# A change to a kernel

A Trainium2 kernel in raw Bass. Each change is traced through the code before it is run; then its result is given, and at the end why.

## The inputs

From the reference program:

~~~python
D_MODEL = 2048
BATCH = 1
SEQ = 256
DEPTH = 2
DEC_BATCH = 8
DEC_SEQ = 4
PAST_LEN = 2048
PAGE_SIZE = 128
HEAD_DIM = 128
H_A = 4
H_B = 4
H_C = 8
D_A = H_A * HEAD_DIM
D_B = H_B * HEAD_DIM
D_C = H_C * HEAD_DIM
D_MIX = D_A + D_B + D_C
D_FF = 4 * D_MODEL
CONV_W = 4
CHUNK = 64
ROPE_BASE = 10000.0
GATE_SOFTCAP = 15.0
NORM_EPS = 1e-6
IN_SPLITS = (D_A, D_A, D_A, D_A, H_A, H_A, D_B, D_B, D_B, D_B, D_C, D_C, D_C, D_C, H_C, H_C)
N_IN = 4 * D_A + 2 * H_A + 4 * D_B + 4 * D_C + 2 * H_C
kernel_name = 'hybrid_mlstm_retention_gdn_decoder_step'
_drawn_inputs = setup_inputs
def setup_inputs(seed: int = 0) -> dict:
    key = jax.random.key(seed)
    ks = jax.random.split(key, 24)
    f32 = jnp.float32
    nrm = lambda k, shape, s: jax.random.normal(k, shape, f32) * s
    gain = lambda k, n: 1.0 + 0.02 * jax.random.normal(k, (DEPTH, n), f32)
    dt = jnp.exp(jax.random.uniform(ks[20], (DEPTH, H_C), f32, math.log(1e-3), math.log(1e-1)))
    gate_bias = jnp.concatenate([
        -1.0 + 0.1 * jax.random.normal(ks[21], (DEPTH, H_A), f32),
        jnp.linspace(3.0, 6.0, H_A, dtype=f32)[None, :] + 0.1 * jax.random.normal(ks[22], (DEPTH, H_A), f32)], axis=-1)
    return {
        'x_prompt': nrm(ks[0], (BATCH, SEQ, D_MODEL), 1.0),
        'x_sample': nrm(ks[1], (DEC_BATCH, DEC_SEQ, D_MODEL), 1.0),
        'state_mlstm_C': nrm(ks[2], (DEPTH, DEC_BATCH, H_A, HEAD_DIM, HEAD_DIM), 0.3),
        'state_mlstm_n': nrm(ks[3], (DEPTH, DEC_BATCH, H_A, HEAD_DIM), 0.3),
        'state_mlstm_m': nrm(ks[4], (DEPTH, DEC_BATCH, H_A), 0.5),
        'state_ret_S': nrm(ks[5], (DEPTH, DEC_BATCH, H_B, HEAD_DIM, HEAD_DIM), 0.5),
        'state_gdn_S': nrm(ks[6], (DEPTH, DEC_BATCH, H_C, HEAD_DIM, HEAD_DIM), 0.1),
        'state_gdn_conv': nrm(ks[7], (DEPTH, DEC_BATCH, CONV_W - 1, 3 * D_C), 1.0),
        'norm_mix_pre': gain(ks[8], D_MODEL),
        'norm_mix_post': gain(ks[9], D_MODEL),
        'norm_mlp_pre': gain(ks[10], D_MODEL),
        'norm_mlp_post': gain(ks[11], D_MODEL),
        'w_in': nrm(ks[12], (DEPTH, D_MODEL, N_IN), D_MODEL ** -0.5),
        'mlstm_gate_bias': gate_bias,
        'gdn_conv_w': nrm(ks[13], (DEPTH, CONV_W, 3 * D_C), CONV_W ** -0.5),
        'gdn_A_log': jnp.log(jax.random.uniform(ks[14], (DEPTH, H_C), f32, 1.0, 16.0)),
        'gdn_dt_bias': dt + jnp.log(-jnp.expm1(-dt)),
        'norm_mlstm': gain(ks[15], D_A),
        'norm_ret': gain(ks[16], D_B),
        'norm_gdn': gain(ks[17], HEAD_DIM),
        'w_out': nrm(ks[18], (DEPTH, D_MIX, D_MODEL), D_MIX ** -0.5),
        'w_up': nrm(ks[19], (DEPTH, D_MODEL, D_FF), D_MODEL ** -0.5),
        'w_down': nrm(ks[23], (DEPTH, D_FF, D_MODEL), D_FF ** -0.5),
    }
def setup_inputs(seed=0):
    import zlib
    import numpy as np
    out = dict(_drawn_inputs(seed))
    spreads = {}
    factors = {'norm_mlp_pre': 2.786,
     'norm_mlp_post': 3.193,
     'norm_mlstm': 28.154,
     'norm_ret': 25.849,
     'norm_gdn': 20.699,
     'norm_mix_post': 2.853}
    for name, (base, spread) in spreads.items():
        noise = np.random.default_rng([zlib.crc32(name.encode()), seed]).standard_normal(out[name].shape)
        drawn = base * np.exp(spread * noise) if base else spread * noise
        out[name] = __import__('jax').numpy.asarray(drawn.astype(out[name].dtype))
    for name, factor in factors.items():
        out[name] = (out[name] * factor).astype(out[name].dtype)
    return out
~~~

## The kernel

This version passes the check below. Parts that the changes do not touch are left out, as marked.

~~~python
from contextlib import ExitStack
import numpy as np
import concourse.bass as bass
from concourse import mybir
F32 = mybir.dt.float32
F32R = mybir.dt.float32r
ACT = mybir.ActivationFunctionType
ALU = mybir.AluOpType
DEPTH = 2
D_MODEL = 2048
D_FF = 4 * D_MODEL
HD = 128
SEQ = 256
NB = 8
DS = 4
NS = NB * DS
T = SEQ + NS
TILES = ((0, 128, 128), (128, 256, 128), (256, 288, 32))
NC_ = D_MODEL // HD
H_C, H_B, H_A = 8, 4, 4
HEADS = H_C + H_B + H_A
SCALE = HD ** -0.5
# ... lines 23 to 29 left out
LEVELS = 5
# ... lines 31 to 34 left out
CB_N = CB_P + NB * (DS + CONVW - 1)
CO = CB_N - (CONVW - 1)
EXT_P = SEQ + 1
EXT = EXT_P + NB * (DS + 1)
AUX_GAIN, AUX_TAP, AUX_STATE = 0, 1, 16
# ... lines 40 to 46 stand in the diff
LAST_SLOTS = {0: 0, 1: 1, 2: 2, 3: 3, 4: 4, 5: 5, 8: 6, 10: 6}
def shape_constants():
# ... lines 49 to 65 left out
    pair = np.zeros((HD, 2), f)
# ... lines 67 to 75 left out
    for h in range(H_B):
        dist = t[None, :] - i[:, None]
        dmat[:, h, :SEQ] = np.where(dist >= 0, np.exp(np.maximum(dist, 0) * lg[h]), 0.0)
        ds = np.arange(NS)[None, :] - np.arange(NS)[:, None]
# ... lines 80 to 98 left out
def build(nc, d):
    with ExitStack() as ctx:
        def sb(name, shape, dt=F32):
            return ctx.enter_context(nc.sbuf_tensor(name, shape, dt))
        sems = {}
        def sem(name):
            if name not in sems:
                sems[name] = ctx.enter_context(nc.semaphore(name))
            return sems[name]
        X = sb("X", [128, NC_, T])
        Y = sb("Y", [128, NC_, T])
# ... lines 110 to 113 left out
        WL = [sb(f"WL{i}", [128, NC_, HD], F32R) for i in range(2)]
# ... lines 115 to 117 left out
        ONES = sb("ONES", [128, HD])
        S, RS = sb("S", [128, T]), sb("RS", [128, T])
        EPSC = sb("EPSC", [128, 1])
# ... lines 121 to 125 left out
        Z = [sb(f"Z{i}", [128, 4, T]) for i in range(2)]
        AUX = [sb(f"AUX{i}", [128, AUXW]) for i in range(2)]
        BC = [sb(f"BC{i}", [128, BCW]) for i in range(2)]
        SIN = sb("SIN", [128, NB, HD])
# ... lines 130 to 145 left out
        XT = scratch([128, T])
        Q2 = scratch([128, T])
        RS4 = scratch([128, HD])
        scratch([128, 64])
        TR = scratch([128, 4, HD])
        V_ = scratch([128, 3, HD])
# ... lines 152 to 154 left out
        DX = scratch([128, T])
        QK2 = scratch([128, 2, T])
        assert ybase[0] <= NC_ * T
        KS4, VS4 = XT[:, 0:HD], XT[:, HD:2 * HD]
        NX, NX_S = DX, Y[:].rearrange("p c t -> p (c t)")[:, dx_at + SEQ:dx_at + SEQ + HD]
        CB = sb("CB", [128, 3, CB_N])
        CB0 = CB[:, :, 0:CONVW - 1]
        AE = sb("AE", [128, 6, CO])
        ACC, EE = AE[:, 0:3], AE[:, 3:6]
        QKG = sb("QKG", [128, 2, T])
        AM = sb("AM", [128, T])
        SC = sb("SC", [128, 416])
        PMS = sb("PMS", [128, T + HD])
        PM, S1 = PMS[:, 0:T], PMS[:, T:T + HD]
        XM, XM_S = PM, PMS[:, SEQ:SEQ + HD]
        RHS = sb("RHS", [128, 2, HD])
        SMALLS = sb("SMALLS", [128, HD])
        SMALL = SMALLS[:, 0:2 * NS].rearrange("p (a b) -> p a b", b=NS)
        SQH, LG, GATE = [sb(n, [128, T]) for n in ("SQH", "LG", "GATE")]
# ... lines 174 to 179 stand in the diff
        ZG, GE, GT, GU = SC[:, 0:T], PM, DX, QKG[:, 0]
        ROWA, ROWB = Z[1][:, 3], yf[:, 1568:1568 + T]
        AR, EM, IR = [Z[1][0:H_A, j] for j in range(3)]
        EXTF, EXTI, EXTM = [yf[0:H_A, j:j + EXT] for j in (2048, 2848, 2848 + EXT)]
        F0, MC = QKG[0:H_A, 1], AM[0:H_A, :]
        UPE = [ACC[:, 0, 0:T], ACC[:, 1, 0:T]]
        UPT = [EE[:, 0, 0:T], EE[:, 1, 0:T]]
        PU = [ctx.enter_context(nc.psum_tensor(f"PU{i}", [128, 512], F32)) for i in range(2)]
        PABCD = ctx.enter_context(nc.psum_tensor("PABCD", [128, 4, 512], F32))
        PE_ = ctx.enter_context(nc.psum_tensor("PE_", [128, 512], F32))
        PF = ctx.enter_context(nc.psum_tensor("PF", [128, 512], F32))
        PA, PB, PC, PD = [PABCD[:, i] for i in range(4)]
# ... lines 192 to 252 left out
        def aux_count(kind, x):
            n, nk, hk, par, pair = x
# ... lines 255 to 260 left out
        def _(sp):
            def load(c, unit):
                k = slice(4 * c, 4 * c + 4)
                src = d["w"][unit, :, k] if isinstance(unit, int) else d["w"][bass.ds(unit, 1), :, k].rearrange("a p k m -> p (a k) m")
# ... lines 265 to 303 left out
                pool.wait_ge(sem("state_in"), 16 * (n + 1))
# ... lines 305 to 322 left out
                pool.dma_start(d["bc"][l * HEADS + H_C:l * HEADS + H_C + H_B], d["k_rows"]).then_inc(sem("ret_rows_out"), 16)
# ... lines 324 to 361 left out
        def _(pe):
            def mm(out, lhsT, rhs, start=True, stop=True):
                return nc.tensor.matmul(out, lhsT, rhs, start=start, stop=stop, skip_group_check=True)
            def turn(out, in_):
                return nc.tensor.transpose(out, in_, IDENT)
            def unit_part(Q, t, kind, l, x):
# ... lines 368 to 373 left out
                for k in (2 * kk, 2 * kk + 1):
# ... lines 375 to 383 left out
                    last = mm(PU[s % 2][:, 0:T], WL[s % 2][:, k], hi[:, k], False, k == NC_ - 1)
                if kk == 7:
                    last.then_inc(sem("unit_done"), 1)
            def norm_sum(e, c, slot, first=False, last=False):
                pe.wait_ge(sem("squares"), NC_ * e + c + 1)
                mm(PC[:, 0:T], ONES[:], SQ[:, slot], first, last).then_inc(sem("squares_summed"), 1)
# ... lines 390 to 401 stand in the diff
                    pe.wait_ge(*gate("weights", l))
# ... lines 403 to 422 left out
            def linear_head(step, kind, x):
                n, nk, hk, par, pair = x
                mls = kind == "mls"
# ... lines 426 to 429 left out
                    pe.wait_ge(sem("head_done"), n + 1)
                if step == 0 and not mls:
                    pe.wait_ge(sem("z_ready"), 4 * n + 4)
# ... lines 433 to 435 left out
                if step == 2:
                    if mls:
                        pe.wait_ge(sem("z_ready"), 4 * n + 4)
# ... lines 439 to 441 left out
                    pe.wait_ge(sem("k_spread"), n + 1)
                    pe.wait_ge(sem(f"{kind}_v_spread"), nk + 1)
                    for dst, src, spread in ((PA, k, KS4), (PB, v, VS4)):
                        for j in range(2):
                            turn(dst[:, j * HD:(j + 1) * HD], src[:, j * HD:(j + 1) * HD])
                        last = turn(dst[:, SEQ:SEQ + HD], spread)
                    last.then_inc(sem("kv_turned"), 1)
# ... lines 449 to 455 left out
                    pe.wait_ge(sem("state_in"), 16 * (n + 1))
# ... lines 457 to 461 left out
                    i.then_inc(sem("state_read"), 1)
# ... lines 463 to 487 left out
                pe.wait_ge(sem("head_squares"), n + 1)
# ... lines 489 to 496 left out
            def gdn_front(t, x):
                n, nk, hk, par, pair = x
                for c, slot in ((0, 20), (1, 24)):
                    if t == slot:
# ... lines 501 to 503 left out
                        mm(PE_[:, 0:T], ONES[:], EE[:, c, 0:T]).then_inc(sem("gdn_sums"), 1)
            def gdn_head(t, x):
                n, nk, hk, par, pair = x
# ... lines 507 to 523 stand in the diff
                        i = mm(PC[:, a:b], kt, k[:, a:b])
                    i.then_inc(sem("gdn_kk"), 1)
                    pe.wait_ge(sem("head_done"), n + 1)
# ... lines 527 to 532 stand in the diff
                        i = turn(PD[:, j * HD:(j + 1) * HD], src)
                    i.then_inc(sem("gdn_root_turned"), 1)
                if t == ROOT_SLOT + 1:
# ... lines 536 to 538 left out
                    i.then_inc(sem("gdn_root_square"), 1)
                if t == ROOT_SLOT + 2:
# ... lines 541 to 552 stand in the diff
                        else:
                            pe.wait_ge(sem("gdn_inverse"), LEVELS * nk + lev)
# ... lines 555 to 591 stand in the diff
                    pe.wait_ge(sem("gdn_probs"), 2 * (nk + 1))
                    mm(PF[:, 0:HD], U_[:, 0], SC[:, 0:HD], False, False)
                    mm(PF[:, HD:SEQ], S1, QKG[:, 0, HD:SEQ], False, False)
# ... lines 595 to 603 stand in the diff
                if kind == "gdn":
                    gdn_head(t, x)
                elif kind in ("ret", "mls"):
                    for step, slot in (LAST_SLOTS if last else LINEAR_SLOTS).items():
# ... lines 608 to 611 left out
            def quad(Q, kind, l, x, front=None, last_head=None):
                for t in range(SLOTS):
# ... lines 614 to 616 left out
                    if last_head:
                        mixer(t, "mls", l, last_head, last=True)
                    if front:
                        gdn_front(t, front)
            pe.sem_inc(sem("unit_done"), 2)
# ... lines 622 to 628 stand in the diff
            def fn(out, in_, f=ACT.Copy, **kw):
                return nc.scalar.activation(out, in_, f, **kw)
# ... lines 631 to 637 left out
            def prenorm(l, e, gain):
# ... lines 639 to 642 left out
                for i in range(NC_ + 3):
                    c = i
                    if c < NC_:
                        if e == 0 and c % 4 == 0:
                            act.wait_ge(sem(f"x_in{c // 4}"), 16)
                        if c % 2 == 0:
                            act.wait_ge(sem("x_updated"), 16 * l + 4 * e + c // 2 + 1)
# ... lines 650 to 676 stand in the diff
                    act.wait_ge(sem("gate_in"), 16 * 4 * (l + 1))
                    fn(GP[:, 1:2], GP[:, 1:2], ACT.Exp).then_inc(gate("rate", 0)[0], 1)
                if t == 17:
                    act.wait_ge(*gate("biased", l))
                    fn(GE[0:64], ZG[0:64], ACT.Exp, scale=2.0 / SOFTCAP).then_inc(gate("tanh_exp", 0)[0], 1)
                    fn(GE[64:96], ZG[64:96], ACT.Copy, scale=0.0, bias=1.0).then_inc(gate("idle_rows", 0)[0], 1)
                    fn(GE[96:128], ZG[96:128], ACT.Exp, scale=-1.0).then_inc(gate("beta_exp", 0)[0], 1)
# ... lines 684 to 700 left out
            def store_prompt_state(n):
                act.wait_ge(sem("state_kept"), n + 1)
                act.dma_start(d["sout"][bass.ds(n, 1), :, 0:HD].rearrange("a p e -> p (a e)"), SOUT[:]).then_inc(sem("prompt_out"), 16)
            def spread(out, a, name):
# ... lines 705 to 710 stand in the diff
                fn(LG[:], GATE[:], ACT.Ln).then_inc(sem("gate_log"), 1)
            def head_scale(n):
                act.wait_ge(sem("head_sums"), n + 1)
                fn(SQH[:], PF[:, 0:T], ACT.Ln, scale=1.0 / HD, bias=EPSC[:, 0:1]).then_inc(sem("head_log"), 1)
                act.wait_ge(sem("scale_log"), n + 1)
                fn(GATE[:], LG[:], ACT.Exp, scale=-1.0).then_inc(sem("head_scale"), 1)
            def linear_head(step, kind, x):
                n, nk, hk, par, pair = x
                mls = kind == "mls"
# ... lines 720 to 735 left out
                    act.wait_ge(sem("kv_turned"), n + 1)
# ... lines 737 to 756 left out
                    fn(SQH[:], HHD[:], ACT.Square).then_inc(sem("head_squares"), 1)
                if step == 8:
                    head_scale(n)
            def gdn_front(t, x):
                n, nk, hk, par, pair = x
                z = Z[par]
                for c in range(3):
                    first = CONV_SLOTS[c]
                    if t == first:
                        act.wait_ge(sem("z_ready"), 4 * n + c + 1)
                        if c == 0:
                            act.wait_ge(sem(f"aux_in{par}"), aux_count("gdn", x))
# ... lines 769 to 781 left out
                    if t == first + 7 and c < 2:
                        act.wait_ge(sem("gdn_qkv"), 6 * nk + 2 * c + 2)
                        fn(EE[:, c, 0:T], z[:, c], ACT.Square).then_inc(sem("gdn_squares"), 1)
                for c, slot in ((0, 21), (1, 25)):
                    if t == slot:
                        act.wait_ge(sem("gdn_sums"), 2 * nk + c + 1)
# ... lines 788 to 793 stand in the diff
                    fn(CNEW[:, :, 0:3], CB[:, :, SEQ:SEQ + 3]).then_inc(sem("cnew_ready"), 1)
                    cs = CB[:, :, CB_P:CB_N].rearrange("p c (b w) -> p c b w", b=NB)
                    for c in range(3):
                        fn(CNEW[:, c, 3:].rearrange("p (b w) -> p b w", b=NB), cs[:, c, :, DS:]).then_inc(sem("cnew_ready"), 1)
                if t == 31:
                    act.wait_ge(sem("cnew_ready"), 4 * (nk + 1))
                    act.dma_start(d["cnew"][bass.ds(nk, 1)].rearrange("a p w -> p (a w)"),
                                  CNEW[:].rearrange("p c w -> p (c w)")).then_inc(sem("cnew_out"), 16)
# ... lines 802 to 809 stand in the diff
                    fn(DX, DX, ACT.Exp, scale=-1.0).then_inc(sem("gdn_decay"), 1)
                    act.wait_ge(sem("gdn_dx2"), 3 * (nk + 1))
                    fn(SC[:, 0:T], SC[:, 0:T], ACT.Exp).then_inc(sem("gdn_decay2"), 1)
                if t == 5:
                    act.wait_ge(sem("kv_turned"), n + 1)
                    act.wait_ge(sem("gdn_cur"), 3 * (nk + 1))
                for j, (a, b, m) in enumerate(TILES):
                    if t == 5 + j:
                        fn(KW[:, j], PA[:, j * HD:(j + 1) * HD], scale=CUR[:, j, 2:3]).then_inc(sem("gdn_kept"), 1)
                        fn(V_[:, j], PB[:, j * HD:(j + 1) * HD], scale=CUR[:, j, 1:2]).then_inc(sem("gdn_kept"), 1)
                if t == ROOT_SLOT:
                    act.wait_ge(sem("gdn_root_turned"), nk + 1)
# ... lines 822 to 843 stand in the diff
                    act.wait_ge(sem("gdn_u1"), nk + 1)
# ... lines 845 to 852 stand in the diff
                if kind == "gdn":
                    gdn_head(t, x)
                elif kind in ("ret", "mls"):
                    for step, slot in (LAST_SLOTS if last else LINEAR_SLOTS).items():
# ... lines 857 to 860 left out
            def quad(Q, kind, l, x, front=None, last_head=None):
                for t in range(SLOTS):
# ... lines 863 to 868 left out
                    if kind in ("out", "down_last") and c == 7:
                        output_squares(t, kind, l, x)
                    if kind in ("up", "up_first") and c == 7:
                        act.wait_ge(sem("up_relu"), up_units(l, x, s) + 1)
                        fn(UPT[s % 2], UPE[s % 2], ACT.Square).then_inc(sem("up_square"), 1)
# ... lines 874 to 883 stand in the diff
            walk(act, lambda l: prenorm(l, 0, NG0), quad, after_out, after_mlp)
# ... lines 885 to 888 left out
        def _(dve):
            tt, ts, stt = nc.vector.tensor_tensor, nc.vector.tensor_scalar, nc.vector.scalar_tensor_tensor
# ... lines 891 to 905 left out
                    dve.wait_ge(sem("rs_ready"), e + 1)
# ... lines 907 to 911 left out
            def gates(t, l):
# ... lines 913 to 918 left out
                    dve.wait_ge(sem("s_ready"), 2 * l + 1)
# ... lines 920 to 996 left out
                if t == 31:
                    dve.wait_ge(*gate("turned", l))
                    for dst, src in ((COLA, PE_), (COLB, PF)):
                        nc.vector.tensor_copy(dst[:, 0:2].rearrange("p a b -> p (a b)"), src[:, 0:SEQ]).then_inc(gate("cols", 0)[0], 1)
                        nc.vector.tensor_copy(dst[0:NS, 2], src[0:NS, SEQ:SEQ + HD]).then_inc(gate("cols", 0)[0], 1)
                    for dst, src, c in ((COLA, PE_, 32), (COLB, PF, 64)):
                        for r in range(1, 4):
                            nc.vector.tensor_copy(dst[NS * r:NS * r + NS, 2, c:c + 32], src[0:NS, SEQ + c:SEQ + c + 32])\
                                .then_inc(gate("cols", 0)[0], 1)
# ... lines 1006 to 1015 stand in the diff
                y = YY
                if silu:
                    tt(HHD[:], YY, Z[par][:, 3], ALU.mult).then_inc(sem("y_gated"), 1)
                    y = HHD
                return y
            def store_u(n, l, c, y):
                ts(UH[:, c].rearrange("p a t -> p (a t)"), y[:], 1.0, None, ALU.mult).then_inc(sem("uh_head"), 1)
                dve.wait_ge(sem("uh_head"), n + 1)
                tt(UL[:, c].rearrange("p a t -> p (a t)"), y[:], UH[:, c].rearrange("p a t -> p (a t)").bitcast(F32), ALU.subtract)\
                    .then_inc(sem("ul_ready"), 1)
                dve.wait_ge(sem("ul_ready"), l * (NC_ * MLP_Q) + n + 1)
                dve.sem_inc(sem("head_done"), 1)
            def add_state(n):
                dve.wait_ge(sem("sample_state"), n + 1)
                dve.wait_ge(sem("state_decayed"), n + 1)
                dve.wait_ge(sem("state_kept"), n + 1)
                dec = CDEC.rearrange("p (r b) e -> p r (b e)", b=2)
                tt(dec, dec, PABCD[:, :, 0:2 * HD], ALU.add).then_inc(sem("state_ready"), 1)
            def chunk_of(kind, hk):
                base = {"gdn": 0, "ret": H_C, "mls": H_C + H_B}[kind]
                return bass.ds(base + hk, 1)
            def linear_head(step, kind, l, x):
                n, nk, hk, par, pair = x
                mls = kind == "mls"
                z, bc, aux = Z[par], BC[par], AUX[par]
# ... lines 1041 to 1087 left out
                if step == 3:
                    dve.wait_ge(sem(f"{kind}_out"), nk + 1)
                    if mls:
# ... lines 1091 to 1103 left out
                        tt(NOUT[:, 1:], NOUT[:, 1:], PD[:, HD + 1:HD + 1 + NB], ALU.add).then_inc(sem("mls_nout"), 1)
                        nc.vector.tensor_copy(NOUT[:, 0:1], PD[:, HD:HD + 1]).then_inc(sem("mls_nout"), 1)
                    else:
                        nc.vector.tensor_copy(YY, PF[:, 0:T]).then_inc(sem("ret_kept_out"), 1)
                if step == 4 and not mls:
# ... lines 1109 to 1115 stand in the diff
                if step == 10:
                    add_state(n)
            def silu_count(l, kind, hk):
                return l * (H_C + H_B) + (H_C if kind == "ret" else 0) + hk + 1
            def gdn_head(t, l, x):
                n, nk, hk, par, pair = x
                bc = BC[par]
# ... lines 1123 to 1128 left out
                    dve.wait_ge(sem(f"bc_in{par}"), aux_count("gdn", x))
# ... lines 1130 to 1134 left out
                if t == 3:
# ... lines 1136 to 1142 left out
                    tt(NX, EYES[:], XM, ALU.subtract).then_inc(sem("gdn_root"), 1)
                    dve.wait_ge(sem("scores"), n + 1)
                    dve.wait_ge(sem("gdn_decay2"), nk + 1)
                    stt(SC[:, 0:SEQ], PF[:, 0:SEQ], SCALE, SC[:, 0:SEQ], ALU.mult, ALU.mult).then_inc(sem("gdn_scores"), 1)
                    stt(SC[:, SEQ:T], PF[:, SEQ:T], SCALE, SC[:, SEQ:T], ALU.mult, ALU.mult).then_inc(sem("gdn_scores"), 1)
# ... lines 1148 to 1156 stand in the diff
                    tt(sc, sc, con["c_causal"][:].unsqueeze(1).to_broadcast([128, 2, HD]), ALU.mult).then_inc(sem("gdn_probs"), 1)
                    tt(SC[:, SEQ:T], SC[:, SEQ:T], con["c_causal_s"][:], ALU.mult).then_inc(sem("gdn_probs"), 1)
                if INVERSE_SLOT <= t < INVERSE_SLOT + 2 * LEVELS:
                    lev, second = divmod(t - INVERSE_SLOT, 2)
                    mask = con["c_levels"]
                    if not second:
                        dve.wait_ge(sem("gdn_P"), LEVELS * nk + lev + 1)
                        tt(PM[:, 0:SEQ].rearrange("p (a b) -> p a b", a=2), PD[:, 0:SEQ].rearrange("p (a b) -> p a b", a=2),
# ... lines 1165 to 1179 stand in the diff
                if t == 23:
                    dve.wait_ge(sem("gdn_ks"), nk + 1)
                    stt(RHS[:, 0], PB[:, HD:2 * HD], CUR[:, 1, 1:2], V_[:, 1], ALU.mult, ALU.subtract).then_inc(sem("gdn_rhs"), 1)
                if t == 26:
                    dve.wait_ge(sem("prompt_state"), n + 1)
# ... lines 1185 to 1197 stand in the diff
                for c in range(3):
                    first = CONV_SLOTS[c]
                    taps = TAPS_A_SLOT[c]
                    if first < t <= first + CONVW // taps:
                        if t == first + 1:
# ... lines 1203 to 1215 left out
                        tt(z[:, c, 0:SEQ], ACC[:, c, 0:SEQ], EE[:, c, 0:SEQ], ALU.mult).then_inc(sem("gdn_qkv"), 1)
                        tt(z[:, c, SEQ:T].rearrange("p (b t) -> p b t", b=NB), samples(ACC, c), samples(EE, c), ALU.mult)\
                            .then_inc(sem("gdn_qkv"), 1)
# ... lines 1219 to 1221 left out
                        tt(QK2[:, c], z[:, c], EE[:, c, 0:T], ALU.mult).then_inc(sem("gdn_qk"), 1)
# ... lines 1223 to 1225 left out
            def evac(Q, s, kind, l, x):
# ... lines 1227 to 1230 left out
                        dve.wait_ge(sem("s_ready"), 2 * l + 1)
                    par = 0 if kind == "first" else 1 - x[3]
                    i = tt(Z[par][:, s], psum, S[:], ALU.mult)
                    i.then_inc(sem("z_ready"), 1)
                    dve.wait_ge(sem("z_ready"), z_before(Q, kind, l, x) + s + 1)
# ... lines 1236 to 1238 left out
                        dve.wait_ge(sem("s_ready"), 2 * l + 2)
# ... lines 1240 to 1248 left out
                else:
                    c = bass.ds(4 * x[1] + s, 1)
                    yc = Y[:, c].rearrange("p a t -> p (a t)")
                    if kind == "down0":
                        ts(yc, psum, 1.0, None, ALU.mult).then_inc(sem("y_added"), 1)
                    else:
# ... lines 1255 to 1260 stand in the diff
                u = up_units(l, x, s)
                dve.wait_ge(sem("up_square"), u + 1)
                c = bass.ds(4 * x[1] + s, 1)
# ... lines 1264 to 1276 left out
            def quad(Q, kind, l, x, front=None, last_head=None):
                for t in range(SLOTS):
                    mixer(t, kind, l, x)
                    if last_head:
                        mixer(t, "mls", l, last_head, last=True)
                    if t % 2:
                        lo_part(Q, t // 2 + 4)
                    if front:
# ... lines 1285 to 1290 stand in the diff
                for g in range(8):
# ... lines 1292 to 1295 left out
            def after_mlp(l):
# ... lines 1297 to 1299 left out
                dve.sem_inc(sem("layer_free"), 1)
            for a, v in ((ONES, 1.0), (EPSC, EPS), (ROWA, 0.0), (CB0, 0.0), (CUR, 0.0), (COLA, 0.0), (COLB, 0.0), (SMALLS, 0.0), (PMS, 0.0)):
                nc.vector.memset(a if a is CB0 else a[:], v).then_inc(sem("constants_set"), 1)
            dve.wait_ge(sem("constants_set"), 9)
            dve.sem_inc(sem("ones_set"), 1)
# ... lines 1305 to 1310 stand in the diff
            walk(dve, lambda l: prenorm_lo(l, 0, NG0), quad, after_out, after_mlp)
def kernel(**inputs):
# ... lines 1313 to 1315 left out
    D = DEPTH
# ... lines 1317 to 1388 left out
    d["bc"] = nc.dram_tensor("gate_rows", (D * HEADS, BCW), F32, kind="Internal").ap()
# ... lines 1390 to 1401 left out
~~~

## The check

Each version is built for the chip and then run in the instruction-level simulator with its race detector on. The run must end, and the outputs must be finite and agree with the reference within bounds. A version can fail by a data race, a semaphore race, a deadlock, NaN or inf, wrong values, a read of memory that it has not written, or a refusal by the build. The simulator fills memory that was never written with NaN and refuses most reads of bytes that still belong to an earlier tile.

## Change 1, to the kernel above

~~~diff
--- before.py
+++ after.py
@@ -40,7 +40,7 @@
 AUXW = AUX_STATE + T
 CONVS = 3 * NB * (CONVW - 1)
 BCW = 2 * T + NS
-ROOT_SLOT, INVERSE_SLOT = 5, 9
+ROOT_SLOT, INVERSE_SLOT, READ_SLOT = 5, 8, 10
 CONV_SLOTS = (8, 16, 24)
 EXP_AFTER, LOG_AFTER, TAPS_A_SLOT = (4, 4, 3), (5, 5, 4), (1, 1, 2)
 LINEAR_SLOTS = {0: 1, 1: 2, 2: 4, 3: 6, 4: 8, 5: 9, 8: 12, 10: 15}
@@ -174,6 +174,7 @@
         HHD, YY = AM, PM
         LW = EE.rearrange("p a b -> p (a b)")[:, 0:416]
         SQ = AE[:].rearrange("p a b -> p (a b)")[:, 0:4 * T].rearrange("p (a b) -> p a b", b=T)
+        SQSUM = AE[:].rearrange("p a b -> p (a b)")[:, 4 * T:5 * T]
         GWf = Y[:].rearrange("p c t -> p (c t)")[:, 0:NC_ * HD].rearrange("p (c m) -> p c m", m=HD)
         RESETS = Y[:].rearrange("p c t -> p (c t)")[:, 2560:2560 + T]
         yf = Y[:].rearrange("p c t -> p (c t)")
@@ -390,12 +391,12 @@
             def norm_part(t, kind, l, x):
                 if kind in ("first", "up_first") and t < 8:
                     for c in (2 * t, 2 * t + 1):
-                        norm_sum(4 * l + (2 if kind == "up_first" else 0), c, c % 4, c == 0, c == NC_ - 1)
-                if kind in ("out", "down_last") and t % 8 == 3:
-                    first = isinstance(x[1], int)
-                    units = {0: (), 1: (), 2: (0, 1), 3: (2,)}[t // 8] if first else (t // 8 - 1,)
-                    for s in units:
-                        norm_sum(4 * l + (1 if kind == "out" else 3), 4 * x[1] + s, s % 4, first and s == 0)
+                        norm_sum(2 * l + (1 if kind == "up_first" else 0), c, c % 4, c == 0, c == NC_ - 1)
+            def output_sum(e):
+                pe.wait_ge(sem("output_squares"), NC_ * (e + 1))
+                pe.wait_ge(sem("squares_added"), (NC_ - 2) * (e + 1) + 1)
+                mm(PC[:, 0:T], ONES[:], SQSUM, True, False)
+                mm(PC[:, 0:T], ONES[:], SQ[:, 3], False, True).then_inc(sem("output_summed"), 1)
             def gates(t, l):
                 if t == 8:
                     pe.wait_ge(sem("constants_in"), 16 * len(con))
@@ -507,17 +508,8 @@
                 v = Z[par][:, 2]
                 if t == 2:
                     pe.wait_ge(sem("gdn_qk"), 2 * (nk + 1))
-                    pe.wait_ge(sem("gdn_qkv"), 6 * (nk + 1))
+                    pe.wait_ge(sem("k_spread"), n + 1)
                     pe.wait_ge(sem("state_ready"), n + 1)
-                    pe.wait_ge(sem("k_spread"), n + 1)
-                    pe.wait_ge(sem("z_ready"), 4 * n + 4)
-                    k, zf = QK2[:, 1], Z[par][:].rearrange("p c t -> p (c t)")
-                    for dst, src, spread in ((PA, k, KS4), (PB, v, zf[:, 2 * T + SEQ:2 * T + SEQ + HD])):
-                        for j in range(2):
-                            turn(dst[:, j * HD:(j + 1) * HD], src[:, j * HD:(j + 1) * HD])
-                        last = turn(dst[:, SEQ:SEQ + HD], spread)
-                    last.then_inc(sem("kv_turned"), 1)
-                if t == 3:
                     q, k = QK2[:, 0], QK2[:, 1]
                     stationary = (k[:, 0:HD], k[:, HD:SEQ], KS4)
                     for (a, b, m), kt in zip(TILES, stationary):
@@ -527,6 +519,15 @@
                     for (a, b, m), kt in zip(TILES, stationary):
                         i = mm(PF[:, a:b], kt, q[:, a:b])
                     i.then_inc(sem("scores"), 1)
+                if t == 4:
+                    pe.wait_ge(sem("gdn_qkv"), 6 * (nk + 1))
+                    pe.wait_ge(sem("gdn_v_spread"), nk + 1)
+                    k = QK2[:, 1]
+                    for dst, src, spread in ((PA, k, KS4), (PB, v, VS4)):
+                        for j in range(2):
+                            turn(dst[:, j * HD:(j + 1) * HD], src[:, j * HD:(j + 1) * HD])
+                        last = turn(dst[:, SEQ:SEQ + HD], spread)
+                    last.then_inc(sem("kv_turned"), 1)
                 if t == ROOT_SLOT:
                     pe.wait_ge(sem("gdn_root"), 2 * (nk + 1))
                     for j, src in enumerate((XM[:, 0:HD], XM[:, HD:SEQ], XM_S)):
@@ -541,12 +542,11 @@
                     pe.wait_ge(sem("gdn_root_sum"), nk + 1)
                     for j in range(2):
                         c = slice(j * HD, (j + 1) * HD)
-                        mm(PE_[:, 2 * j * HD:(2 * j + 1) * HD], Q2[:, c], NX[:, c])
-                        mm(PE_[:, (2 * j + 1) * HD:(2 * j + 2) * HD], NX[:, c], Q2[:, c])
+                        mm(PE_[:, c], NX[:, c], Q2[:, c])
                     mm(PC[:, T:T + NS], NX_S, Q2[:, SEQ:T]).then_inc(sem("gdn_root_inverse"), 1)
                 if INVERSE_SLOT <= t < INVERSE_SLOT + 2 * LEVELS:
                     lev, second = divmod(t - INVERSE_SLOT, 2)
-                    R, TT = [TR[:, 1], TR[:, 3]], [TR[:, 0], TR[:, 2]]
+                    R, TT = [TR[:, 0], TR[:, 1]], [TR[:, 2], TR[:, 3]]
                     if not second:
                         if lev == 0:
                             pe.wait_ge(sem("gdn_root_inverse_kept"), 2 * (nk + 1))
@@ -555,37 +555,43 @@
                         for j in range(2):
                             i = mm(PD[:, j * HD:(j + 1) * HD], AM[:, j * HD:(j + 1) * HD], R[j])
                         i.then_inc(sem("gdn_P"), 1)
+                        for j in range(2):
+                            i = turn(PE_[:, SEQ + j * HD:SEQ + (j + 1) * HD], R[j])
+                        i.then_inc(sem("gdn_turned"), 1)
                     else:
                         pe.wait_ge(sem("gdn_Pm"), LEVELS * nk + lev + 1)
+                        pe.wait_ge(sem("gdn_turned_kept"), LEVELS * nk + lev + 1)
                         for j in range(2):
-                            p = PM[:, j * HD:(j + 1) * HD]
-                            if lev < LEVELS - 1:
-                                mm(PE_[:, 2 * j * HD:(2 * j + 1) * HD], p, TT[j])
-                            i = mm(PE_[:, (2 * j + 1) * HD:(2 * j + 2) * HD], TT[j], p)
+                            i = mm(PE_[:, j * HD:(j + 1) * HD], TT[j], PM[:, j * HD:(j + 1) * HD])
                         i.then_inc(sem("gdn_TR"), 1)
                 if t == 19:
                     pe.wait_ge(sem("gdn_inverse"), LEVELS * (nk + 1))
                     pe.wait_ge(sem("gdn_kept"), 6 * (nk + 1))
-                    mm(PA[:, 0:HD], TR[:, 1], V_[:, 0]).then_inc(sem("gdn_u0"), 1)
-                    pe.wait_ge(sem("gdn_qkg"), 2 * (nk + 1))
-                    pe.wait_ge(sem("state_in"), 16 * (n + 1))
-                    for b in range(NB):
-                        out = PF[:, SEQ + DS * b:SEQ + DS * b + 2 * NS].rearrange("p (a c) -> p a c", c=NS)[:, :, 0:DS]
-                        i = mm(out, SIN[:, b], QKG[:, :, SEQ + DS * b:SEQ + DS * b + DS], b == 0, False)
-                    i.then_inc(sem("state_read"), 1)
+                    mm(PA[:, 0:HD], TR[:, 0], V_[:, 0]).then_inc(sem("gdn_u0"), 1)
+                if READ_SLOT <= t < READ_SLOT + NB:
+                    b = t - READ_SLOT
+                    if b == 0:
+                        pe.wait_ge(sem("gdn_scores"), 2 * (nk + 1))
+                        pe.wait_ge(sem("gdn_qkg"), 2 * (nk + 1))
+                        pe.wait_ge(sem("state_in"), 16 * (n + 1))
+                    out = PF[:, SEQ + DS * b:SEQ + DS * b + 2 * NS].rearrange("p (a c) -> p a c", c=NS)[:, :, 0:DS]
+                    i = mm(out, SIN[:, b], QKG[:, :, SEQ + DS * b:SEQ + DS * b + DS], b == 0, False)
+                    if b == NB - 1:
+                        i.then_inc(sem("state_read"), 1)
+                if t == 18:
+                    pe.wait_ge(sem("gdn_ks_kept"), nk + 1)
+                    turn(PC[:, 0:HD], SMALLS[:]).then_inc(sem("gdn_ks_turned"), 1)
                 if t == 20:
                     pe.wait_ge(sem("gdn_u0_kept"), nk + 1)
                     mm(PB[:, 0:HD], KW[:, 0], U_[:, 0]).then_inc(sem("gdn_s1"), 1)
-                    pe.wait_ge(sem("gdn_ks_kept"), nk + 1)
-                    turn(PC[:, 0:HD], SMALLS[:]).then_inc(sem("gdn_ks_turned"), 1)
+                    pe.wait_ge(sem("gdn_rhs_s"), nk + 1)
+                    mm(PC[:, HD:2 * HD], RS4, RHS[:, 1]).then_inc(sem("gdn_us"), 1)
                 if t == 22:
                     pe.wait_ge(sem("gdn_s1_kept"), nk + 1)
-                    pe.wait_ge(sem("gdn_rhs_s"), nk + 1)
                     mm(PB[:, HD:2 * HD], QKG[:, 1, HD:SEQ], S1).then_inc(sem("gdn_ks"), 1)
-                    mm(PC[:, HD:2 * HD], RS4, RHS[:, 1]).then_inc(sem("gdn_us"), 1)
                 if t == 24:
                     pe.wait_ge(sem("gdn_rhs"), nk + 1)
-                    mm(PA[:, HD:2 * HD], TR[:, 3], RHS[:, 0]).then_inc(sem("gdn_u1"), 1)
+                    mm(PA[:, HD:2 * HD], TR[:, 1], RHS[:, 0]).then_inc(sem("gdn_u1"), 1)
                 if t == 26:
                     pe.wait_ge(sem("gdn_u1_kept"), nk + 1)
                     mm(PB[:, 2 * HD:3 * HD], KW[:, 1], U_[:, 1]).then_inc(sem("prompt_state"), 1)
@@ -595,9 +601,10 @@
                     mm(PF[:, HD:SEQ], U_[:, 1], SC[:, HD:SEQ], False, False)
                     pe.wait_ge(sem("sample_values"), n + 1)
                     mm(PF[:, SEQ:T], U_[:, 2], SC[:, SEQ:T], False, True).then_inc(sem("gdn_out"), 1)
-                if t == 29:
+                if t == 28:
+                    pe.wait_ge(sem("gdn_head"), nk + 1)
                     head_sums(n)
-                if t == 28:
+                if t == 27:
                     pe.wait_ge(sem("state_kept"), n + 1)
                     sample_state(n)
             def mixer(t, kind, l, x, last=False):
@@ -622,7 +629,7 @@
             pe.sem_inc(sem("psum_read"), 2)
             pe.wait_ge(sem("ones_set"), 1)
             walk(pe, None, quad,
-                 lambda l: norm_sum(4 * l + 1, NC_ - 1, 3, last=True), lambda l: norm_sum(4 * l + 3, NC_ - 1, 3, last=True))
+                 lambda l: output_sum(2 * l), lambda l: output_sum(2 * l + 1))
         @block.scalar
         def _(act):
             act.preload_act_table_set("natural_log_exp_and_others")
@@ -650,27 +657,27 @@
                         fn(HH[:, c], X[:, c], scale=gain[:, c:c + 1]).then_inc(sem("hh_ready"), 1)
                     c = i - 3
                     if c >= 4:
-                        act.wait_ge(sem("squares_summed"), NC_ * (4 * l + e) + c - 3)
+                        act.wait_ge(sem("squares_summed"), NC_ * (2 * l + e // 2) + c - 3)
                     if c >= 0:
                         fn(SQ[:, c % 4], X[:, c], ACT.Square).then_inc(sem("squares"), 1)
-                norm_scale(4 * l + e, S, "s_ready")
+                norm_scale("squares_summed", NC_ * (2 * l + e // 2 + 1), S, "s_ready")
             def output_squares(t, kind, l, x):
                 s = t // 8
                 c = 4 * x[1] + s
-                e = 4 * l + (1 if kind == "out" else 3)
+                e = 2 * l + (0 if kind == "out" else 1)
                 if not isinstance(x[1], int):
-                    act.wait_ge(sem("squares_summed"), NC_ * e + c - 3)
+                    act.wait_ge(sem("squares_added"), (NC_ - 2) * e + c - 3)
                 if kind == "out":
                     act.wait_ge(sem("y_ready"), l * NC_ + c + 1)
                 else:
                     act.wait_ge(sem("y_added"), (l * MLP_Q + x[0]) * NC_ + c + 1)
                 act.sem_inc(sem("act_passes"), 1)
-                fn(SQ[:, s:s + 1].rearrange("p a t -> p (a t)"), Y[:, bass.ds(c, 1)].rearrange("p a t -> p (a t)"), ACT.Square)\
-                    .then_inc(sem("squares"), 1)
-            def norm_scale(e, dst, name):
-                act.wait_ge(sem("squares_summed"), NC_ * (e + 1))
-                fn(dst[:], PC[:, 0:T], ACT.Ln, scale=1.0 / D_MODEL, bias=EPSC[:, 0:1]).then_inc(sem("norm_log"), 1)
-                act.wait_ge(sem("norm_log"), e + 1)
+                dst = SQSUM if isinstance(c, int) and c == 0 else SQ[:, s]
+                fn(dst, Y[:, bass.ds(c, 1)].rearrange("p a t -> p (a t)"), ACT.Square).then_inc(sem("output_squares"), 1)
+            def norm_scale(summed, count, dst, name):
+                act.wait_ge(sem(summed), count)
+                fn(dst[:], PC[:, 0:T], ACT.Ln, scale=1.0 / D_MODEL, bias=EPSC[:, 0:1]).then_inc(sem(f"{name}_log"), 1)
+                act.wait_ge(sem(f"{name}_log"), count // NC_ if summed == "squares_summed" else count)
                 fn(dst[:], dst[:], ACT.Exp, scale=-0.5).then_inc(sem(name), 1)
             def gates(t, l):
                 if t == 14:
@@ -705,6 +712,7 @@
                 fn(out.rearrange("p (r t) -> p r t", t=NS), a[:, SEQ:T].unsqueeze(1).to_broadcast([128, 4, NS])).then_inc(sem(name), 1)
             def gate_exp(n, par):
                 act.wait_ge(sem("z_ready"), 4 * n + 4)
+                act.wait_ge(sem("head_done"), n + 1)
                 fn(GATE[:], Z[par][:, 3], ACT.Exp, scale=-1.0).then_inc(sem("gate_exp"), 1)
             def gate_log(n):
                 act.wait_ge(sem("gate_sum"), n + 1)
@@ -788,6 +796,9 @@
                         fn(EE[:, c, 0:T], PE_[:, 0:T], ACT.Ln, bias=EPSC[:, 0:1]).then_inc(sem("gdn_l2_log"), 1)
                         act.wait_ge(sem("gdn_l2_log"), 2 * nk + c + 1)
                         fn(EE[:, c, 0:T], EE[:, c, 0:T], ACT.Exp, scale=-0.5).then_inc(sem("gdn_l2"), 1)
+                if t == 28:
+                    act.wait_ge(sem("gdn_qk"), 2 * (nk + 1))
+                    spread(KS4, QK2[:, 1], "k_spread")
                 if t == 30:
                     act.wait_ge(sem("cnew_out"), 16 * (nk + 1))
                     act.wait_ge(sem("gdn_conv_in"), 9 * (nk + 1))
@@ -802,8 +813,8 @@
             def gdn_head(t, x):
                 n, nk, hk, par, pair = x
                 if t == 0:
-                    act.wait_ge(sem("gdn_qk"), 2 * (nk + 1))
-                    spread(KS4, QK2[:, 1], "k_spread")
+                    act.wait_ge(sem("gdn_qkv"), 6 * (nk + 1))
+                    spread(VS4, Z[par][:, 2], "gdn_v_spread")
                 if t == 1:
                     act.wait_ge(sem(f"bc_in{par}"), aux_count("gdn", x))
                     act.wait_ge(sem("gdn_dx"), 3 * (nk + 1))
@@ -822,22 +833,26 @@
                     fn(XT, PD[:, 0:T]).then_inc(sem("gdn_root_kept"), 1)
                 if t == ROOT_SLOT + 2:
                     act.wait_ge(sem("gdn_root_inverse"), nk + 1)
-                    fn(TR.rearrange("p a b -> p (a b)"), PE_[:]).then_inc(sem("gdn_root_inverse_kept"), 1)
+                    fn(TR[:, 0:2].rearrange("p a b -> p (a b)"), PE_[:, 0:SEQ]).then_inc(sem("gdn_root_inverse_kept"), 1)
                     fn(RS4.rearrange("p (r t) -> p r t", t=NS), PC[:, T:T + NS].unsqueeze(1).to_broadcast([128, 4, NS]))\
                         .then_inc(sem("gdn_root_inverse_kept"), 1)
+                if INVERSE_SLOT <= t < INVERSE_SLOT + 2 * LEVELS and (t - INVERSE_SLOT) % 2 == 0:
+                    act.wait_ge(sem("gdn_turned"), LEVELS * nk + (t - INVERSE_SLOT) // 2 + 1)
+                    fn(TR[:, 2:4].rearrange("p a b -> p (a b)"), PE_[:, SEQ:2 * SEQ]).then_inc(sem("gdn_turned_kept"), 1)
                 if t == 6:
                     gate_exp(n, par)
-                if t == 8:
+                if t == 9:
                     gate_log(n)
+                if t == 18:
+                    act.wait_ge(sem("state_read"), n + 1)
+                    fn(SMALL[:, 0], PF[:, T:T + NS]).then_inc(sem("gdn_ks_kept"), 1)
                 if t == 19:
                     act.wait_ge(sem("gdn_u0"), nk + 1)
                     fn(U_[:, 0], PA[:, 0:HD]).then_inc(sem("gdn_u0_kept"), 1)
-                    act.wait_ge(sem("state_read"), n + 1)
-                    fn(SMALL[:, 0], PF[:, T:T + NS]).then_inc(sem("gdn_ks_kept"), 1)
                 if t == 20:
                     act.wait_ge(sem("gdn_s1"), nk + 1)
                     fn(S1, PB[:, 0:HD]).then_inc(sem("gdn_s1_kept"), 1)
-                if t == 22:
+                if t == 21:
                     act.wait_ge(sem("gdn_us"), nk + 1)
                     fn(U_[:, 2], PC[:, HD:2 * HD], scale=-1.0).then_inc(sem("sample_values"), 1)
                 if t == 24:
@@ -845,8 +860,9 @@
                     fn(U_[:, 1], PA[:, HD:2 * HD], scale=-1.0).then_inc(sem("gdn_u1_kept"), 1)
                 if t == 27:
                     store_prompt_state(n)
-                    act.wait_ge(sem("gdn_head"), nk + 1)
-                    fn(SQH[:], HHD[:], ACT.Square).then_inc(sem("head_squares"), 1)
+                    act.wait_ge(sem("gdn_out"), nk + 1)
+                    fn(HHD[:], PF[:, 0:T]).then_inc(sem("gdn_head"), 1)
+                    fn(SQH[:], PF[:, 0:T], ACT.Square).then_inc(sem("head_squares"), 1)
                 if t == 29:
                     head_scale(n)
             def mixer(t, kind, l, x, last=False):
@@ -874,10 +890,10 @@
                     if t % 2:
                         hi_part(Q, (t + 1) // 2 + 4)
             def after_out(l):
-                norm_scale(4 * l + 1, RS, "rs_ready")
+                norm_scale("output_summed", 2 * l + 1, RS, "rs_ready")
                 prenorm(l, 2, NG[:, 1])
             def after_mlp(l):
-                norm_scale(4 * l + 3, RS, "rs_ready")
+                norm_scale("output_summed", 2 * l + 2, RS, "rs_ready")
             act.wait_ge(sem("ones_set"), 1)
             for p in range(5):
                 hi_part(0, p)
@@ -1006,10 +1022,11 @@
             def cap_gate(n):
                 dve.wait_ge(sem("gate_exp"), n + 1)
                 ts(GATE[:], GATE[:], CAP, 1.0, ALU.min, ALU.add).then_inc(sem("gate_sum"), 1)
-            def finish(n, par, silu):
+            def finish_log(n):
                 dve.wait_ge(sem("head_log"), n + 1)
                 dve.wait_ge(sem("gate_log"), n + 1)
                 stt(LG[:], SQH[:], 0.5, LG[:], ALU.mult, ALU.add).then_inc(sem("scale_log"), 1)
+            def finish_rest(n, par, silu):
                 dve.wait_ge(sem("head_scale"), n + 1)
                 stt(YY, HHD[:], AUX[par][:, AUX_GAIN:AUX_GAIN + 1], GATE[:], ALU.mult, ALU.mult).then_inc(sem("y_head"), 1)
                 dve.wait_ge(sem("y_head"), n + 1)
@@ -1109,7 +1126,8 @@
                     dve.wait_ge(sem("ret_centered"), nk + 1)
                     nc.vector.tensor_copy(HHD[:], PC[:, 0:T]).then_inc(sem("ret_head"), 1)
                 if step == 8:
-                    y = finish(n, par, not mls)
+                    finish_log(n)
+                    y = finish_rest(n, par, not mls)
                     if not mls:
                         dve.wait_ge(sem("y_gated"), silu_count(l, kind, hk))
                     store_u(n, l, chunk_of(kind, hk), y)
@@ -1148,9 +1166,6 @@
                 if t == ROOT_SLOT + 1:
                     dve.wait_ge(sem("gdn_root_square"), nk + 1)
                     tt(Q2, PD[:, 0:T], EYES[:], ALU.add).then_inc(sem("gdn_root_sum"), 1)
-                if t == 18:
-                    stt(QKG[:, 0], QK2[:, 0], SCALE, bc[:, T:2 * T], ALU.mult, ALU.mult).then_inc(sem("gdn_qkg"), 1)
-                    tt(QKG[:, 1], QK2[:, 1], bc[:, T:2 * T], ALU.mult).then_inc(sem("gdn_qkg"), 1)
                 if t == 19:
                     dve.wait_ge(sem("gdn_scores"), 2 * (nk + 1))
                     sc = SC[:, 0:SEQ].rearrange("p (a b) -> p a b", a=2)
@@ -1165,15 +1180,14 @@
                            mask[:, lev].unsqueeze(1).to_broadcast([128, 2, HD]), ALU.mult).then_inc(sem("gdn_Pm"), 1)
                     else:
                         dve.wait_ge(sem("gdn_TR"), LEVELS * nk + lev + 1)
-                        pe4 = PE_[:].rearrange("p (a b) -> p a b", a=4)
+                        r = TR[:, 0:2].rearrange("p a b -> p (a b)")
                         if lev:
                             dve.wait_ge(sem("gdn_inverse"), LEVELS * nk + lev)
-                        tt(TR[:, 1::2], TR[:, 1::2], pe4[:, 1::2], ALU.subtract).then_inc(sem("gdn_inverse"), 1)
-                        if lev < LEVELS - 1:
-                            if lev:
-                                dve.wait_ge(sem("gdn_inverse_n"), (LEVELS - 1) * nk + lev)
-                            tt(TR[:, 0::2], TR[:, 0::2], pe4[:, 0::2], ALU.subtract).then_inc(sem("gdn_inverse_n"), 1)
-                if t == 21:
+                        tt(r, r, PE_[:, 0:SEQ], ALU.subtract).then_inc(sem("gdn_inverse"), 1)
+                if t == 8:
+                    stt(QKG[:, 0], QK2[:, 0], SCALE, bc[:, T:2 * T], ALU.mult, ALU.mult).then_inc(sem("gdn_qkg"), 1)
+                    tt(QKG[:, 1], QK2[:, 1], bc[:, T:2 * T], ALU.mult).then_inc(sem("gdn_qkg"), 1)
+                if t == 19:
                     dve.wait_ge(sem("gdn_ks_turned"), nk + 1)
                     dve.wait_ge(sem("gdn_kept"), 6 * (nk + 1))
                     stt(RHS[:, 1], PC[:, 0:HD], CUR[:, 2, 1:2], V_[:, 2], ALU.mult, ALU.subtract).then_inc(sem("gdn_rhs_s"), 1)
@@ -1185,13 +1199,15 @@
                     dve.wait_ge(sem("gdn_s1_kept"), nk + 1)
                     dve.wait_ge(sem("prompt_out"), 16 * (n + 1))
                     stt(SOUT[:], S1, bc[:, T + SEQ - 1:T + SEQ], PB[:, 2 * HD:3 * HD], ALU.mult, ALU.add).then_inc(sem("state_kept"), 1)
-                    dve.wait_ge(sem("gdn_out"), nk + 1)
-                    nc.vector.tensor_copy(HHD[:], PF[:, 0:T]).then_inc(sem("gdn_head"), 1)
+                if t == 29:
+                    add_state(n)
                 if t == 30:
-                    add_state(n)
-                    y = finish(n, par, True)
-                    dve.wait_ge(sem("y_gated"), silu_count(l, "gdn", hk))
-                    store_u(n, l, chunk_of("gdn", hk), y)
+                    finish_log(n)
+            def gdn_tail(l, x):
+                n, nk, hk, par, pair = x
+                y = finish_rest(n, par, True)
+                dve.wait_ge(sem("y_gated"), silu_count(l, "gdn", hk))
+                store_u(n, l, chunk_of("gdn", hk), y)
             def gdn_front(t, x):
                 n, nk, hk, par, pair = x
                 aux, z = AUX[par], Z[par]
@@ -1255,6 +1271,17 @@
                         tt(yc, yc, psum, ALU.add).then_inc(sem("y_added"), 1)
                     dve.wait_ge(sem("y_added"), (l * MLP_Q + x[0]) * NC_ + 4 * x[1] + s + 1)
                 dve.sem_inc(sem("psum_read"), 1)
+                if kind in ("out", "down_last"):
+                    add_square(kind, l, x, s)
+            def add_square(kind, l, x, s):
+                c = 4 * x[1] + s - 1
+                if isinstance(c, int) and c < 1:
+                    return
+                e = 2 * l + (0 if kind == "out" else 1)
+                dve.wait_ge(sem("output_squares"), NC_ * e + c + 1)
+                if not isinstance(c, int) or c > 1:
+                    dve.wait_ge(sem("squares_added"), (NC_ - 2) * e + c)
+                tt(SQSUM, SQSUM, SQ[:, (s - 1) % 4], ALU.add).then_inc(sem("squares_added"), 1)
             def z_before(Q, kind, l, x):
                 return l * (4 * HEADS) if kind == "first" else 4 * (x[0] + 1)
             def store_up(l, x, s):
@@ -1285,6 +1312,8 @@
                         gdn_front(t, front)
                     if t % 8 == 7:
                         evac(Q, t // 8, kind, l, x)
+                        if kind == "gdn" and t == 31:
+                            gdn_tail(l, x)
                         if kind in ("up", "up_first"):
                             store_up(l, x, t // 8)
             def after_out(l):
@@ -1305,6 +1334,7 @@
             dve.sem_inc(sem("layer_free"), 1)
             dve.sem_inc(sem("state_ready"), 1)
             dve.sem_inc(sem("head_done"), 1)
+            dve.sem_inc(sem("squares_added"), 1)
             dve.sem_inc(sem("x_updated"), 8)
             for p in range(4):
                 lo_part(0, p)
~~~

### Trace

**Step 1, the hunks in order.**
- Constants: INVERSE_SLOT 9→8, READ_SLOT = 10. The inverse occupies t = 8..17.
- SQSUM: a new view, AE words 1152..1439, behind SQ at 0..1151.
- PE norm: norm_sum serves prenorms only, with e = 2l or 2l+1. output_sum is new and uses PC, `output_squares`, `squares_added`, `output_summed`.
- PE head: kk/scores at t=2, turns at t=4 with VS4; root and inverse use half of PE_ and turn R into PE_[256:512]. State reads spread over t = 10..17; ks turn 18, us 20, sample_state 27, head_sums 28.
- ACT: new counts and log semaphores, a `head_done` wait in gate_exp, k_spread in gdn_front at t=28, v_spread at t=0, copies of TR[:,2:4]. It also writes HHD from PF.
- DVE: finish split in two, QKG at t=8, rhs_s at 19, add_state at 29, gdn_tail after evac, add_square.

**Step 2, prenorm counts.** Does each increment still match its waits? `squares` is now raised only by prenorm, 16 per norm and two norms per layer. PE waits `NC_ * e + c + 1` with e = 2l or 2l+1. ACT waits for reuse at `NC_*(2l+e//2)+c-3`: in the first norm, c=4 waits for 1 and c=15 for 12, which frees slot c%4. `s_ready_log` receives one per prenorm, and the wait is count//16 = 2l + e//2 + 1. These agree. Whether l is an int or a loop expression is in lines left out; the added `//` is the one new form there.

**Step 3, the running sum of squares.** For e=0, `squares_added` starts at 1. add_square returns for evac units 0 and 1 (c = -1, 0). Unit 2 adds c=1 and makes the value 2; unit 5 adds c=4 from slot (1-1)%4 = 0 and makes 5; unit 15 adds c=14 and makes 15. That is 14 adds, and PE waits for 14+1 = 15. For e=1 the end is 29, the wait 29.

Before writing slot 0 for c=8, ACT waits 8-3 = 5, exactly the add of c=4. For c=4 it waits 1, since c=0 went to SQSUM. DVE's add of c waits 14e+c, the previous add; c=1 waits `output_squares` 16e+2, which covers ACT's c=0 write of SQSUM too.

c=15 stays in SQ[3] (s=3), the operand of the second matmul, which accumulates in PC with start False. All 16 chunks are counted once.

A hang? DVE at unit s waits for the square of unit s-1, which needs y of s-1 and, from c=4 on, the `squares_added` count above, both already reached by then on DVE. No cycle.

**Step 4, bytes of SQSUM.** UPT[0] covers AE words from the EE half on, and LW starts there too. With CO near 312, both overlap SQSUM. Can ACT's first SQSUM write meet an unfinished UPT or LW reader? That write waits for `y_ready` or `y_added` of chunk 0. The down product needs the stored up output, so UPT has been read. The out product contracts over all heads, including the last mls head, though LW's uses are in lines left out. AE, at 6*CO words, holds 1440.

**Step 5, PC after the quads.** output_sum starts PC after all adds. ACT's Ln waits `output_summed`. The next prenorm rewrites SQ only after that wait, and PE reaches SQSUM and SQ[3] before incrementing. PE's next norm_sum into PC waits for `squares`, issued by ACT after its two activations and after waiting on the Ln. Ordered.

**Step 6, t = 0..5.** KS4 is XT[:,0:128], now written one quad early at t=28. Does the current head still read XT? ACT writes XT at t=5 and PE squares it at t=6, long before; ACT's later waits on PE follow that read. In the "first" quad Y also carries gate data. XT's offset is left out; overlap with GWf would be ordered by the gate waits at t=17.

VS4 is written at t=0 after `gdn_qkv`; PE at t=4 waits `gdn_v_spread` nk+1. ACT rewrites XT at t=5 only after `kv_turned`, which stands earlier in the same slot. PE's PC write at t=2 follows `state_ready`, so add_state has left PABCD.

**Step 7, the inverse.** Is the algebra kept? Old R was TR[:,1], TR[:,3] = NXᵀQ2; the new `mm(PE_[:, c], NX[:, c], Q2[:, c])` gives the same in TR[:,0:2]. Old TT was Q2ᵀNX = Rᵀ, now obtained by the transpose.

Trip lev=0: PE waits `gdn_root_inverse_kept` 2, writes PD, turns into PE_[256:512]. ACT copies after `gdn_turned` 1 while DVE masks PD, a different bank. At t=9 PE waits both `gdn_Pm` and `gdn_turned_kept`, so ACT has left PE_ before the writes to PE_[0:256]. DVE subtracts after `gdn_TR`; lev=1 waits `gdn_inverse` 1, so DVE has left PE_ as well. lev=4 ends at t=17. At t=19 PE waits 5(nk+1); gdn_front's PE_ write at t=20 comes after it.

ACT's rewrite of TT follows `gdn_turned` of the new level, itself behind `gdn_inverse` and so behind the old TT read. No bank is shared.

**Step 8, the spread state read.** PE at t=10 waits `gdn_scores`, so DVE has left PF, and `gdn_qkg`, written by DVE at t=8. b=0 starts and clears the bank's bits; b=3 writes PF[268:272] and [300:304], clear columns, hence overwritten. b=7 raises `state_read`. ACT reads PF at t=18 after it. At t=26 the False-start matmuls find columns 0..255 clear and sample columns set, as the sum needs. The PSUM page's first_mm rule in the Trainium skill gives exactly this behaviour, and no printed PF start falls between.

**Step 9, samples.** PE turns SMALLS into PC at 18; DVE reads PC at 19 and raises `gdn_rhs_s`; PE writes PC[128:256] at 20 only after that wait; ACT reads at 21 after `gdn_us`. RS4 was written at t=7 and waited for at t=8. Every hand-over has its wait.

**Step 10, the tail.** ACT reads PF twice at t=27. PE overwrites PF at t=28 only after `gdn_head` and `head_squares`. DVE reads HHD without waiting `gdn_head` directly: is it ordered? `gdn_head` → PE → head_sums → ACT Ln → `head_log`, waited for in finish_log. Yes, transitively.

GATE is read late by gdn_tail; the next ACT write waits `head_done` n+1. The same wait protects HHD against the next ACT copy. sample_state at 27 waits `state_kept`, so DVE has left PB. ACT at 29 waits on DVE at 30, and DVE's printed waits up to there need only ACT's `head_log`; the hidden front lines were placed the same way.

**Step 11, weighing.** No printed line shows a fault. The riskiest new access is PE's write to PE_ beside ACT's copy of the turned halves, closed by `pe.wait_ge(sem("gdn_turned_kept"), LEVELS * nk + lev + 1)`. What remains are unseen aliases of XT and AE and six more semaphores net. The forecast is a pass.

Verdict before the run: it passes the check (chance of passing: 77 in 100).

### Result

The version passed the check.

## Why change 1 passed

A near version failed with a data race:

~~~text
RaceCondition: Single-core race (core 0)
READ(GATE) without proper synchronization with prior op WRITE(GATE) which is Activation instruction #667, but this READ is only synchronized with Activation instructions through #665.
Prior Instruction I-8624 : ACT Activation wait:S[z_ready]>=R[Activation_tmp_8621] out=[dt.float32@GATE_set:[[288, 128], [1, 288]]] in=[dt.float32@Z0_set+864:[[1152, 128], [1, 288]], 0, -1, 0] func=ActivationFunctionType.Exp  update:S[gate_exp]++1
[cut]
~~~

From that version to this one:

~~~diff
--- before.py
+++ after.py
@@ -713,4 +713,5 @@
             def gate_exp(n, par):
                 act.wait_ge(sem("z_ready"), 4 * n + 4)
+                act.wait_ge(sem("head_done"), n + 1)
                 fn(GATE[:], Z[par][:, 3], ACT.Exp, scale=-1.0).then_inc(sem("gate_exp"), 1)
             def gate_log(n):
~~~

The riskiest move is the tail of the gated head. `finish` used to run whole at t = 30. Now only `finish_log` runs there, and `finish_rest`, which reads `GATE[:]`, runs in `gdn_tail`, after `evac(Q, t // 8, kind, l, x)` at t = 31.

That evac is unit 3 and brings `z_ready` to 4(n+1)+4, the value `gate_exp(n+1)` waits for. In the older kernel the read of GATE stood before that increment on DVE, so `z_ready` alone protected it. After the move it no longer does: unless another wait orders it (a gated head's Exp at t = 6 also follows `kv_turned`, which PE raises after its own `head_done` wait), ACT may overwrite GATE with head n+1's Exp before DVE has read head n's.

The line that closes this is `act.wait_ge(sem("head_done"), n + 1)`. The count starts at one and `store_u` adds one per head after the read, so the next head's Exp waits for n+1 finished heads.

The near version differs by that line alone. Its message names the Exp write, waiting on `z_ready` and updating `gate_exp`, and a GATE read synchronized only through #665, not #667. The reader is not named; it is likely the `stt(YY, HHD[:], ...)` in `finish_rest`.

The deciding rule comes from the code and the message: a read moved past the increment that used to release its buffer to another engine needs the next writer to be ordered after it, here by a wait counted after it. The pass itself proves nothing about the chip.

The trace in hindsight. Step 10 decided it: "the next ACT write waits `head_done` n+1" is the line whose removal raced. Step 11 ranked the PE_ hand-over as riskier; that order also holds by printed waits.

Step 7, "No bank is shared": PE_ is one 2 KiB bank, written by PE and read by ACT and DVE; the waits keep them apart in time. Step 10, "need only ACT's `head_log`": `finish_log` also waits `gate_log`, raised by ACT at t = 9, so no cycle follows.

Steps 4 ("CO near 312"), 6 (XT offset) and 10 ("the hidden front lines were placed the same way") leaned on left-out lines or a guess; the pass settles those doubts for the simulator.

To carry over. When a read is moved past the increment that used to release its buffer to another engine, check that the next writer waits on something counted after the moved read.
